# A change to a kernel

A Trainium2 kernel in raw Bass. Each change is traced through the code before it is run; then its result is given, and at the end why.

## The inputs

From the reference program:

~~~python
D_MODEL = 1024
BATCH = 1
SEQ = 512
DEPTH = 2
CHUNK = 64
Q_BLOCK = 128
N_MIXERS = 2
FOX_HEADS = 16
FOX_HEAD_DIM = D_MODEL // FOX_HEADS
HGRN_EXPAND = 128
HGRN_HEADS = D_MODEL // HGRN_EXPAND
HGRN_HEAD_DIM = HGRN_EXPAND
D_FF = -(-8 * D_MODEL // (3 * 256)) * 256
N_FOX = (DEPTH + 1) // 2
N_HGRN = DEPTH // 2
EPS = 1e-6
NORM_EPS = 1e-6
SB_HEADS = 8
SB_HEAD_DIM = 64
SB_WIDTH = SB_HEADS * SB_HEAD_DIM
POOL_WINDOWS = (2, 4, 8, 16)
POOL_GROUPS = len(POOL_WINDOWS)
POOL_WIDTH = D_MODEL - SB_WIDTH
POOL_GROUP_DIM = POOL_WIDTH // POOL_GROUPS
EVEN_IN_WIDTH = 3 * SB_WIDTH + POOL_WIDTH
EVEN_MIX_WIDTH = SB_WIDTH + POOL_WIDTH
GLA_HEADS = 4
GLA_KEY_WIDTH = D_MODEL // 2
GLA_VALUE_WIDTH = D_MODEL
GLA_KEY_DIM = GLA_KEY_WIDTH // GLA_HEADS
GLA_VALUE_DIM = GLA_VALUE_WIDTH // GLA_HEADS
GLA_GATE_RANK = 16
GLA_TAU = 16.0
ODD_IN_WIDTH = 2 * GLA_KEY_WIDTH + 2 * GLA_VALUE_WIDTH + GLA_GATE_RANK
FFN_HIDDEN = 2816
CONV_WIDTH = 3
N_EVEN = (DEPTH + 1) // 2
def setup_inputs(seed=0):
    out = dict(first_inputs(seed))
    for name, value in second_inputs(seed + 1).items():
        if name != "x":
            out[name + "_2"] = value
    return out
def setup_inputs(seed=0):
    import zlib
    import numpy as np
    out = dict(_drawn_inputs(seed))
    spreads = {}
    factors = {'hgrn_gnorm': 4.157,
     'mix_norm_even_2': 6.95,
     'sb_q_gain_2': 8.0,
     'sb_k_gain_2': 8.0,
     'mix_norm_odd_2': 5.328,
     'gla_b_a_2': 32.794,
     'gla_o_gain_2': 24.482,
     'ffn_norm_2': 5.411,
     'ffn_conv_b_2': 8.0}
    for name, (base, spread) in spreads.items():
        noise = np.random.default_rng([zlib.crc32(name.encode()), seed]).standard_normal(out[name].shape)
        drawn = base * np.exp(spread * noise) if base else spread * noise
        out[name] = __import__('jax').numpy.asarray(drawn.astype(out[name].dtype))
    for name, factor in factors.items():
        out[name] = (out[name] * factor).astype(out[name].dtype)
    return out
~~~

## The kernel

This version passes the check below. Parts that the changes do not touch are left out, as marked.

~~~python
from contextlib import ExitStack, contextmanager
import concourse.bass as bass
import numpy as np
from concourse import mybir
F32 = mybir.dt.float32
F32R = mybir.dt.float32r
U32 = mybir.dt.uint32
ACT = mybir.ActivationFunctionType
ALU = mybir.AluOpType
AX_X = mybir.AxisListType.X
P = 128
T = 512
TT = T // P
D = 1024
DT = D // P
FF = 2816
FT = FF // P
IN_UNIT = DT * P
# ... lines 19 to 21 left out
EPS = 1e-6
# ... lines 23 to 27 left out
SB_DIM = 64
# ... lines 29 to 53 left out
COL, _at = {}, 0
# ... lines 55 to 60 left out
    COL[_name] = _at
    _at += _n
N_COLS = _at
# ... lines 64 to 67 left out
PRE_SUM = [0, 2, 4, 6, 8, 9, 10, 11]
# ... lines 69 to 71 left out
def means_at(q):
    return q + 1 + min((q + 1) // 2, len(POST_SUM))
# ... lines 74 to 76 left out
MEAN_BANK = [3, 3, 3, 3, 7, 3, 7, 3]
VALUE_BANK = {0: (0, 4), 2: (0, 4), 4: (4,), 6: (4, 0)}
def build(nc, io, stop=8):
# ... lines 80 to 85 left out
    with ExitStack() as ctx:
        sems = {}
        SHARED = {
# ... lines 89 to 92 left out
            "gla_low": ("fx_logit", 1), "gla_gate_hi": ("fx_gate_hi", 1), "gla_gate": ("fx_gate", 2),
            "gla_min": ("fx_setup", 7), "gla_abs": ("fx_ls", 3),
        }
        def sem(name):
            name = SHARED.get(name, (name,))[0]
            if name not in sems:
                sems[name] = ctx.enter_context(nc.semaphore(name))
            return sems[name]
# ... lines 101 to 116 left out
        x_hi = fixed("x_hi", [P, DT, T], F32R)
        x_lo = fixed("x_lo", [P, DT, T], F32R)
# ... lines 119 to 123 left out
        cols = fixed("cols", [P, N_COLS])
        ident = fixed("ident", [P, P])
        ones = fixed("ones", [P, P])
        at_sq = place[0]
        sq = fixed("sq", [P, 2, T])
        sq_sum = fixed("sq_sum", [P, T])
        ln_ms = fixed("ln_ms", [P, T])
# ... lines 131 to 137 stand in the diff
        class Region:
            def __init__(self, tag):
                self.tag, self.at = tag, arena
            def take(self, name, shape, dt=F32, at=None):
                size = 4 * int(np.prod(shape[1:]))
                offset = self.at if at is None else at
                if at is None:
                    self.at += (size + 31) // 32 * 32
                    assert self.at <= arena_end, (self.tag, name, self.at - arena_end)
                t = nc.alloc_sbuf_tensor_at(f"{self.tag}_{name}", shape, dt, offset=offset)
                return t
        ps = [ctx.enter_context(nc.psum_tensor(f"bank{i}", [P, T], F32)) for i in range(8)]
# ... lines 150 to 163 left out
        def convert_act(act, slot, u, size):
            act.wait_ge(sem(f"raw_ready{slot % 2}"), 8 * (u - slot % 2) + 16)
            act.wait_ge(sem("unit_used"), u + 1)
            nc.scalar.activation(w_hi[:, slot, 0:size], raw[:, slot % 2, 0:size], ACT.Copy).then_inc(sem("hi_ready"), 1)
        def convert_dve(dve, slot, u, size):
            dve.wait_ge(sem("hi_ready"), u + 1)
            nc.vector.tensor_tensor(w_lo[:, slot, 0:size], raw[:, slot % 2, 0:size],
                                    w_hi[:, slot, 0:size].bitcast(F32), ALU.subtract).then_inc(sem("split_ready"), 1)
# ... lines 172 to 185 left out
        def mm3(out, w, x, first, last):
            nc.tensor.matmul(out, w[0], x[0], start=first, stop=False)
            nc.tensor.matmul(out, w[0], x[1], start=False, stop=False)
            return nc.tensor.matmul(out, w[1], x[0], start=False, stop=last)
        def pe_unit_k(slot, bank, ks):
            for k in ks:
                ins = mm3(ps[bank][:], [w[:, slot, k * P:(k + 1) * P] for w in (w_hi, w_lo)],
# ... lines 193 to 283 left out
        def pe_token_group(pe, s, name, b, bank, second):
            def product(k, tt, w_part, x_part, first, last, half=None):
                w = (w_hi, w_lo)[w_part][:, k // 2, 0:IN_UNIT].rearrange("p (n k x) -> p n k x", n=2, k=2)[:, :, k % 2, :]
                return nc.tensor.matmul(ps[bank + tt][:].rearrange("p (n x) -> p n x", n=2),
                                        (x_hi, x_lo)[x_part][:, k, tt * P:(tt + 1) * P], w, start=first, stop=last)
            pe_group(pe, s, u_of(name) + 4 * b, second, product, True)
        def pe_feature_group(pe, s, name, bank, second):
            def product(k, n, w_part, x_part, first, last, half=slice(0, T)):
                at = 256 * n + P * (k % 2)
                return nc.tensor.matmul(ps[bank + n][:, half], (w_hi, w_lo)[w_part][:, k // 2, at:at + P],
                                        (x_hi, x_lo)[x_part][:, k, half], start=first, stop=last)
# ... lines 295 to 299 left out
        def add_before(dve, s, i):
# ... lines 301 to 304 left out
                dve.wait_ge(sem("pre_added"), 7 * s + i - 1)
            so_far = sq[:, 0, :] if i == 1 else sq_sum[:]
            nc.vector.tensor_tensor(sq_sum[:], so_far, sq[:, i % 2, :], ALU.add).then_inc(sem("pre_added"), 1)
        def pe_means_before(pe, s):
            bank = MEAN_BANK[s]
            pe.wait_ge(sem("pre_added"), 7 * s + 7)
# ... lines 311 to 321 stand in the diff
            nc.scalar.activation(sq[:, i % 2, :], src, ACT.Square).then_inc(sem("post_square"), 1)
        def add_after(dve, s, i):
            if not 1 <= i <= DT - 2:
                return
            dve.wait_ge(sem("post_square"), DT * s + i + 1)
            if i >= 2:
                dve.wait_ge(sem("post_added"), 6 * s + i - 1)
            so_far = sq[:, 0, :] if i == 1 else sq_sum[:]
            nc.vector.tensor_tensor(sq_sum[:], so_far, sq[:, i % 2, :], ALU.add).then_inc(sem("post_added"), 1)
        POST_BANKS = ((1, 2), (7, 6)) * 2
        LAST_BANKS = ((3, 0), (2, 3)) * 2
        def pe_means_half(pe, s):
            pe.wait_ge(sem("post_added"), 6 * s + 6)
            pe.wait_ge(sem("y_ready"), DT * s + DT - 1)
            for bank, half in zip(POST_BANKS[s], HALVES):
                nc.tensor.matmul(ps[bank][:, half], ones[:], sq_sum[:, half], start=True, stop=False)
            pe.wait_ge(sem("post_half"), s + 1)
            nc.tensor.matmul(ps[POST_BANKS[s][0]][:, HALVES[0]], ones[:], sq[:, (DT - 1) % 2, HALVES[0]],
                             start=False, stop=True).then_inc(sem("ms_ready"), 1)
        def pe_means_after(pe, s):
            pe.wait_ge(sem("post_square"), DT * s + DT)
            nc.tensor.matmul(ps[POST_BANKS[s][1]][:, HALVES[1]], ones[:], sq[:, (DT - 1) % 2, HALVES[1]],
                             start=False, stop=True).then_inc(sem("ms_ready"), 1)
        def act_rstd(act, q, bank, cols_of=slice(0, T), before=0):
            count = means_at(q) - before
            act.wait_ge(sem("ms_ready"), count)
# ... lines 348 to 360 stand in the diff
        FIRST_COLS = 8 * DT
        def first_part(t, k):
            return t[:, 0, 0:IN_UNIT].rearrange("p (n k x) -> p n k x", n=2, k=2)[:, :, k, :]
        def first_hi(k):
            return nc.scalar.activation(first_part(w_hi, k), first_part(raw, k), ACT.Copy)
        def first_lo(k):
            return nc.vector.tensor_tensor(first_part(w_lo, k), first_part(raw, k), first_part(w_hi, k).bitcast(F32), ALU.subtract)
        def gained_half(s, i, half):
            g = PRE_GAIN[s] + i
            return nc.scalar.activation(x_hi[:, i, half], h[:, i, half], ACT.Copy, scale=cols[:, g:g + 1])
# ... lines 371 to 373 left out
        def low_half(i, s, half):
            g = PRE_GAIN[s] + i
            return nc.vector.scalar_tensor_tensor(x_lo[:, i, half], h[:, i, half], cols[:, g:g + 1],
                                                  x_hi[:, i, half].bitcast(F32), ALU.mult, ALU.subtract)
        def gained_lo(dve, s, i):
            g = PRE_GAIN[s] + i
            dve.wait_ge(sem("xt_hi"), DT * s + i + 1)
            nc.vector.scalar_tensor_tensor(x_lo[:, i, :], h[:, i, :], cols[:, g:g + 1], x_hi[:, i, :].bitcast(F32),
                                           ALU.mult, ALU.subtract).then_inc(sem("xt_ready"), 1)
        def act_enter(act, s, values=None, middle=None):
            unit = u_of(FIRST[s])
            conv = lambda e: convert_act(act, e % 4, unit + e, IN_UNIT)
# ... lines 386 to 421 left out
                for tt in (2, 3):
                    group_done(act, FIRST[s], 0, tt)
                    act_value(values(0, tt), ps[VALUE_BANK[s][0] + tt], None, "v_raw")
            conv(6)
            conv(7)
# ... lines 427 to 433 stand in the diff
            for tt in (2, 3):
                act.wait_ge(sem("v_raw"), s + tt - 1)
                out = values(0, tt)
                nc.scalar.activation(out, out, ACT.Copy, scale=rstd_col[:, tt:tt + 1]).then_inc(sem("tokens_out"), 1)
            if middle is not None:
                middle()
            for k in range(DT):
                act.wait_ge(sem("xn_ready"), DT * (s // 2) + k + 1)
                nc.scalar.activation(x_hi[:, k, :], xn[:, k, :], ACT.Copy).then_inc(sem("xhi_ready"), 1)
# ... lines 443 to 450 left out
        def act_value(out, bank, tt, done):
            src = bank[:].rearrange("p (a b) -> p a b", a=out.shape[1])
            if tt is None:
                nc.scalar.activation(out, src, ACT.Copy).then_inc(sem(done), 1)
            else:
                nc.scalar.activation(out, src, ACT.Copy, scale=rstd_col[:, tt:tt + 1]).then_inc(sem(done), 1)
        def dve_enter(dve, s, middle=None, second=None):
            unit = u_of(FIRST[s])
            split = lambda e: convert_dve(dve, e % 4, unit + e, IN_UNIT)
# ... lines 460 to 473 left out
            elif s <= 4:
# ... lines 475 to 477 left out
                def scaled(i, half=slice(0, T)):
                    nc.vector.tensor_tensor(y[:, i, half], y[:, i, half], rstd[:, half], ALU.mult).then_inc(sem("post_ready"), 1)
                def added(i, half=slice(0, T)):
                    return nc.vector.tensor_tensor(h[:, i, half], h[:, i, half], y[:, i, half], ALU.add)
                def low(n, i):
# ... lines 483 to 488 left out
                for n in (0, 1):
                    dve.wait_ge(sem("rstd_ready"), means_at(POST_SUM[r]) - 1 + n)
                    for i in range(HALF_TILES):
# ... lines 492 to 494 left out
                        if i:
                            low(n, i - 1)
                        elif n:
                            low(0, HALF_TILES - 1)
# ... lines 499 to 501 left out
                low(1, HALF_TILES - 1)
# ... lines 503 to 511 left out
                    add_before(dve, s, i)
            else:
                for e in range(3, 6):
                    split(e)
            split(6)
            split(7)
            if s % 2:
                return
# ... lines 520 to 525 stand in the diff
                else:
                    dve.wait_ge(sem("x_used"), 4 * (s // 2) + k // 2 + 1)
                g = PRE_GAIN[s] + k
                nc.vector.scalar_tensor_tensor(xn[:, k, :], h[:, k, :], cols[:, g:g + 1], rstd[:], ALU.mult,
                                               ALU.mult).then_inc(sem("xn_ready"), 1)
            normal(0)
            for k in range(DT):
# ... lines 533 to 537 left out
                nc.vector.tensor_tensor(x_lo[:, k, :], xn[:, k, :], x_hi[:, k, :].bitcast(F32),
                                        ALU.subtract).then_inc(sem("x_ready"), 1)
# ... lines 540 to 548 left out
        def last_act(act, s, u):
# ... lines 550 to 553 left out
            def copied(n, done):
                nc.scalar.activation(y[:, i, HALVES[n]], ps[LAST_BANKS[s][n]][:, HALVES[n]], ACT.Copy,
                                     scale=cols[:, g:g + 1]).then_inc(sem(done), 1)
# ... lines 557 to 570 left out
        def tile_act(act, s, i, bank, u):
            if s < 4 and i == DT - 1:
                last_act(act, s, u)
            elif s < 4:
# ... lines 575 to 577 left out
                nc.scalar.activation(y[:, i, :], ps[bank][:], ACT.Copy, scale=cols[:, g:g + 1]).then_inc(sem("y_ready"), 1)
# ... lines 579 to 582 left out
        def tile_dve(dve, s, i, bank, u):
# ... lines 584 to 590 left out
            nc.vector.tensor_tensor(h[:, i, :], h[:, i, :], ps[bank][:], ALU.add).then_inc(sem("h_ready"), 1)
# ... lines 592 to 602 left out
        def pe_ffn(pe, s):
# ... lines 604 to 607 left out
            def up_body(j, u, last):
                for c in range(4):
# ... lines 610 to 613 left out
                    elif c == 3:
                        pe.wait_ge(sem("ln_ready"), means_at(PRE_SUM[s]))
# ... lines 616 to 691 left out
        def act_ffn(act, s):
            f = s // 2
            act_enter(act, s)
            def up_body(j, u, last):
                for p in range(2):
# ... lines 697 to 704 left out
                    else:
                        m = FT * (f - 2) + ft
                        cb = COL[f"conv{f - 2}"]
                        for half, buf in enumerate((silu[:, p, :], conv_g[:])):
# ... lines 709 to 711 left out
                            nc.scalar.activation(buf, ps[up_bank(j, 2 * p + half)][:], ACT.Identity,
                                                 bias=cols[:, bass.ds(cb + 6 * FT + idx, 1)],
                                                 scale=cols[:, bass.ds(cb + 4 * FT + idx, 1)]).then_inc(sem("tap_ready"), 1)
# ... lines 715 to 720 left out
                    nc.scalar.activation(a_hi[:, ft, :], gated[:, p, :], ACT.Copy).then_inc(sem("ahi_ready"), 1)
# ... lines 722 to 730 left out
        def dve_ffn(dve, s):
            f = s // 2
            dve_enter(dve, s)
            dve.wait_ge(sem("rstd_ready"), means_at(PRE_SUM[s]))
            def low_part(ft, p):
                dve.wait_ge(sem("ahi_ready"), FT * f + ft + 1)
                nc.vector.tensor_tensor(a_lo[:, ft, :], gated[:, p, :], a_hi[:, ft, :].bitcast(F32),
                                        ALU.subtract).then_inc(sem("a_ready"), 1)
            def up_body(j, u, last):
                for p in range(2):
# ... lines 741 to 743 left out
                    def scale(half):
# ... lines 745 to 749 left out
                        nc.vector.tensor_tensor(bank[:], bank[:], rstd[:], ALU.mult).then_inc(sem("scaled"), 1)
                    def taps(half, buf):
# ... lines 752 to 755 left out
                        nc.vector.scalar_tensor_tensor(buf[:, 1:T], bank[:, 0:T - 1],
                                                       cols[:, bass.ds(cb + 2 * FT + idx, 1)], buf[:, 1:T],
                                                       ALU.mult, ALU.add).then_inc(sem("tap1_ready"), 1)
                        dve.wait_ge(sem("tap1_ready"), 2 * m + half + 1)
                        nc.vector.scalar_tensor_tensor(buf[:, 2:T], bank[:, 0:T - 2],
                                                       cols[:, bass.ds(cb + idx, 1)], buf[:, 2:T],
                                                       ALU.mult, ALU.add).then_inc(sem("conv_ready"), 1)
# ... lines 763 to 845 left out
        def dve_ahead_only(dve, name, lo=0, hi=None):
# ... lines 847 to 920 left out
        def values_pe(v, pt, bank=7):
# ... lines 922 to 1004 left out
        def act_fox(act):
            def gate_split():
                act.wait_ge(sem("cols_loaded"), 32)
                act.wait_ge(sem("gate_loaded"), 16)
                nc.scalar.activation(sixteens(gate_hi), gate_eight(), ACT.Copy).then_inc(sem("fx_gate_hi"), 1)
# ... lines 1010 to 1013 left out
            nc.scalar.activation(g_abs[:], ps[3][:], ACT.Abs, bias=b).then_inc(sem("fx_ls"), 1)
            act.wait_ge(sem("fx_ls"), 1)
            nc.scalar.activation(g_exp[:], g_abs[:], ACT.Exp, scale=-1.0).then_inc(sem("fx_ls"), 1)
            act.wait_ge(sem("fx_ls"), 2)
            nc.scalar.activation(g_abs[:], g_exp[:], ACT.Ln, bias=1.0).then_inc(sem("fx_ls"), 1)
# ... lines 1019 to 1024 left out
            def query(m):
                used(act, u0 + 2 * m)
                nc.scalar.activation(q_hi[:], ps[0][:], ACT.Copy, scale=0.125).then_inc(sem("fx_qh"), 1)
            def key(m):
                used(act, u0 + 2 * m + 1)
                nc.scalar.activation(k_hi[:], ps[1][:], ACT.Copy).then_inc(sem("fx_kh"), 1)
# ... lines 1031 to 1035 left out
            def turned(m, hd):
                wait(act, "fx_turned", 2 * m + hd + 1)
                for bank, at, n, to in FOX_PT_PARTS[hd]:
                    nc.scalar.activation(fpt[hd][:, to:to + n], ps[bank][:, at:at + n], ACT.Copy).then_inc(sem("fx_pt"), 1)
            def output(m):
                wait(act, "fx_pv", m + 1)
                nc.scalar.activation(mix_hi[:, m, :], ps[7][:], ACT.Copy).then_inc(sem("fx_outh"), 1)
# ... lines 1043 to 1060 left out
        def dve_fox(dve):
# ... lines 1062 to 1068 left out
            def gate_split():
                dve.wait_ge(sem("cols_loaded"), 32)
                dve.wait_ge(sem("fx_gate_hi"), 1)
                nc.vector.tensor_tensor(sixteens(gate_lo), gate_eight(), sixteens(gate_hi).bitcast(F32),
                                        ALU.subtract).then_inc(sem("fx_gate"), 2)
# ... lines 1074 to 1083 left out
                nc.vector.tensor_reduce(c_sel[:], odd, AX_X, ALU.add).then_inc(sem("fx_zero"), 1)
# ... lines 1085 to 1137 left out
            def normalise(m, hd):
# ... lines 1139 to 1141 left out
                for qt in range(TT):
                    sl = cols_of(qt)
# ... lines 1144 to 1171 left out
        def pool_fox(pool):
            for a in range(0, P, 16):
                rows, of = slice(a, a + 16), slice(a // 32 * 32, a // 32 * 32 + 16)
                for to, at, n in ((0, COL["fox_b"], 1), (1, COL["onehot"], FOX_HEADS)):
                    pool.dma_start(c_cols[rows, to:to + n], io["cols"][of, at:at + n], allow_slow_non_contiguous=True).then_inc(sem("fx_rows"), 16)
# ... lines 1177 to 1242 left out
        def pe_hgrn(pe):
# ... lines 1244 to 1262 left out
            def near(m):
                wait(pe, "hg_pr", 6 * m + 6)
                wait(pe, "hg_acc", 4 * m)
                for tt in range(TT):
                    sl = slice(tt * P, (tt + 1) * P)
# ... lines 1268 to 1280 left out
            def output(b):
# ... lines 1282 to 1286 left out
                for tt in range(TT):
                    sl = slice(tt * P, (tt + 1) * P)
# ... lines 1289 to 1362 left out
        def act_hgrn(act):
# ... lines 1364 to 1374 left out
            for p in range(HEADS + 3):
                m, b, o = p - 1, p - 2, p - 3
                proj, lev, out, norm = p < HEADS, 0 <= m < HEADS, 0 <= b < HEADS, 0 <= o < HEADS
                def level(l):
# ... lines 1379 to 1381 left out
                    elif lev:
# ... lines 1383 to 1385 left out
                        for tt in range(TT):
                            mid = tt * P + 63
                            nc.scalar.activation(lv[0][:, tt * P:mid + 1], hb[:, tt * P:mid + 1], ACT.Exp,
                                                 bias=hb[:, mid:mid + 1], scale=-1.0)
                        wait(act, "hg_neg", m + 1)
                        for tt in range(TT):
                            sl = slice(tt * P + 64, (tt + 1) * P)
# ... lines 1393 to 1435 left out
                def decayed():
                    if lev:
                        wait(act, "hg_kdt", m)
                        for tt in range(TT):
                            sl = slice(tt * P, (tt + 1) * P)
# ... lines 1441 to 1500 left out
        def dve_hgrn(dve):
# ... lines 1502 to 1529 left out
            def take(head, l):
                sc = scs[head % 2][:]
                wait(dve, "hg_acc", 4 * head + l - 1)
                if l == 4:
                    nc.vector.copy_predicated(tiles(sc), lv_mask[:, 3:4, :].to_broadcast([P, TT, P]),
                                              tiles(ps[6][:])).then_inc(sem("hg_acc"), 1)
                    return
                bank = ps[2 + l // 2][:, 256 * (l % 2):256 * (l % 2) + 256]
                y_ = 64 >> l
                out = sc.rearrange("p (t g x y) -> p t g x y", t=TT, x=2, y=y_)[:, :, :, 1, :]
                mask = lv_mask[:, l - 1:l, :].rearrange("p o (g x y) -> p o g x y", x=2, y=y_)[:, :, :, 1, :]
                nc.vector.copy_predicated(out, mask.to_broadcast([P, TT, 64 // y_, y_]),
                                          bank.rearrange("p (t g y) -> p t g y", t=TT, y=y_)).then_inc(sem("hg_acc"), 1)
            for p in range(HEADS + 3):
# ... lines 1544 to 1584 left out
                def states():
                    if out:
# ... lines 1587 to 1590 left out
                        for c in (1, 2):
                            wait(dve, "hg_st", 3 * b + c)
                            nc.vector.scalar_tensor_tensor(st[:, c, :], st[:, c - 1, :], decs[b % 2][:, c:c + 1],
                                                           ps[5][:, c * P:(c + 1) * P], ALU.mult, ALU.add).then_inc(sem("hg_st"), 1)
                def normed():
                    if norm:
                        wait(dve, "hg_rstd", 2 * o + 2)
                        g = COL["hgrn_norm"]
                        nc.vector.scalar_tensor_tensor(ho, ps[7][:], cols[:, g:g + 1], hr, ALU.mult, ALU.mult).then_inc(sem("hg_on"), 1)
# ... lines 1600 to 1611 left out
                if proj:
# ... lines 1613 to 1638 left out
                    nc.vector.tensor_scalar(hk[p % 2][:], sg1, lbt[:, 8, p:p + 1], lbt[:, 7, p:p + 1],
                                            ALU.mult, ALU.add).then_inc(sem("hg_k"), 1)
# ... lines 1641 to 1643 left out
                    nc.vector.tensor_tensor_scan(hb[:], scan_mask[:], sg0, 0.0, ALU.mult, ALU.add).then_inc(sem("hg_b"), 1)
# ... lines 1645 to 1664 left out
        def pool_hgrn(pool):
            used(pool, u_of("hgrn_v") - 1)
            nc.gpsimd.dma_start(lv_mask[:], io["lv_mask"]).then_inc(sem("hg_consts"), 16)
            nc.gpsimd.dma_start(scan_mask[:], io["scan_mask"]).then_inc(sem("hg_consts"), 16)
            for m in range(HEADS):
                wait(pool, "hg_b", m + 1)
                for l in range(1, LEVELS):
# ... lines 1672 to 1675 left out
                    nc.gpsimd.tensor_tensor(d_[:, :, 0, :], middle, b_[:, :, 0, :], ALU.subtract).then_inc(sem("hg_d"), 1)
                wait(pool, "hg_lv", 5 * m)
                v = lambda t: t.rearrange("p (g x) -> p g x", x=8)
                nc.gpsimd.tensor_tensor(v(near_q[:]), v(hb[:]), v(hb[:])[:, :, 3:4].to_broadcast([P, T // 8, 8]),
                                        ALU.subtract).then_inc(sem("hg_d"), 1)
# ... lines 1681 to 1828 left out
        def act_sb(act):
# ... lines 1830 to 1832 left out
            def raw_out(n, unit, bank):
# ... lines 1834 to 1837 left out
                nc.scalar.activation(qk_of(n)[:], ps[bank][:], ACT.Copy).then_inc(sem("sb_raw"), 1)
            def norm_ln(n):
                wait(act, "sb_ms", n + 1)
                nc.scalar.activation(factors[n], ps[NORM_BANK[n]][:], ACT.Ln, bias=SB_DIM * EPS if n % 2 == 0 else EPS,
                                     scale=1.0 if n % 2 == 0 else 1.0 / SB_DIM).then_inc(sem("sb_ln"), 1)
            def norm_exp(n):
                wait(act, "sb_ln", n + 1)
                nc.scalar.activation(factors[n], factors[n], ACT.Exp, scale=-0.5).then_inc(sem("sb_rstd"), 1)
            def pool_input(g, unit, bank):
                used(act, unit)
                nc.scalar.activation(px[:, g, :], ps[bank][:], ACT.Copy).then_inc(sem("sb_px"), 1)
# ... lines 1849 to 1857 left out
            def turned(m, hd):
                wait(act, "sb_turned", 2 * m + hd + 1)
                for bank, at, n, to in PT_PARTS[hd]:
                    nc.scalar.activation(s_fail[hd][:, to:to + n], ps[bank][:, at:at + n], ACT.Copy).then_inc(sem("sb_pt"), 1)
            def output(m):
                wait(act, "sb_pv", m + 1)
                nc.scalar.activation(mix_hi[:, m, :], ps[SB_VALUES[m]][:], ACT.Copy).then_inc(sem("sb_outh"), 1)
            def pool_scaled(n):
# ... lines 1866 to 1869 left out
                nc.scalar.activation(B[2], ps[1][:], ACT.Copy, scale=cols[:, c:c + 1]).then_inc(sem("sb_pscaled"), 1)
                wait(act, "sb_pscaled", n + 1)
                nc.scalar.activation(mix_hi[:, 4 + g, :], B[2], ACT.Copy).then_inc(sem("sb_phi"), 1)
# ... lines 1873 to 1942 left out
        def dve_sb(dve):
# ... lines 1944 to 1955 left out
            def pool_window(n):
# ... lines 1957 to 1964 left out
                for r in range(g + 1):
# ... lines 1966 to 1968 left out
                    nc.vector.tensor_tensor(dst[:, sh:T], src[:, sh:T], src[:, 0:T - sh], ALU.add).then_inc(sem("sb_window"), 1)
# ... lines 1970 to 1975 left out
                nc.vector.tensor_tensor(px[:, g, 0:16], dst[:, 0:16], px[:, g, 0:16], ALU.subtract).then_inc(sem("sb_pooled"), 1)
            def pool_low(n):
                g = POOL_ORDER[n]
                wait(dve, "sb_phi", n + 1)
                nc.vector.tensor_tensor(mix_lo[:, 4 + g, :], B[2], mix_hi[:, 4 + g, :].bitcast(F32),
                                        ALU.subtract).then_inc(sem("sb_pool_out"), 1)
# ... lines 1982 to 1988 left out
            def remaining(m, heads=(0, 1)):
                for g, (hd, tiles, _) in enumerate(SB_GROUPS):
# ... lines 1991 to 1994 left out
                    for qt in tiles:
                        n = P * (qt + 1)
                        rev = s_fail[hd][:, cols_of(qt)][:, ::-1]
                        nc.vector.tensor_tensor_scan(rev, rev, s_zero[:, 0:n], 1.0, ALU.mult, ALU.add).then_inc(sem("sb_cum"), 1)
# ... lines 1999 to 2005 left out
            def output(m):
                wait(dve, "sb_outh", m + 1)
                nc.vector.tensor_tensor(mix_lo[:, m, :], ps[SB_VALUES[m]][:], mix_hi[:, m, :].bitcast(F32),
                                        ALU.subtract).then_inc(sem("sb_out"), 1)
            for n in range(4):
                group_done(dve, "sb_qk", 0, n)
                nc.vector.tensor_tensor(qk_of(n)[:], ps[n][:], rstd[:], ALU.mult).then_inc(sem("sb_scaled"), 1)
# ... lines 2013 to 2044 left out
        def pool_sb(pool):
            used(pool, u_of("sb_v") - 1)
            for part, (to, of) in enumerate(((ROWS, ROWS), (ROWS, ROWS[::-1]))):
                for i, name in enumerate(("ident", "negmask_strict")):
                    if part:
                        for a, b in zip(to, of):
                            nc.gpsimd.dma_start(s_mask_raw[a, 2 + i, :], io[name][b, :]).then_inc(sem("sb_consts"), 16)
                    else:
                        nc.gpsimd.dma_start(s_mask_raw[:, i, :], io[name]).then_inc(sem("sb_consts"), 16)
            for dst, name in ((s_block, "block_ones"), (p_inv, "pool_inv"), (pool_w, "pool_w")):
                nc.gpsimd.dma_start(dst[:], io[name]).then_inc(sem("sb_consts"), 16)
# ... lines 2056 to 2066 left out
        gst = ga.take("st", [P, NCH, 2 * P])
        ga.at = at_st + 24 * 1024
        gdec = ga.take("dec", [P, NCH])
        g_ssq = ga.take("ssq", [P, TT])
        g_rs = ga.take("rs", [P, TT])
        g_tokens = (2, 7)
# ... lines 2073 to 2084 stand in the diff
            wait(pe, "gla_gate", 1)
# ... lines 2086 to 2099 stand in the diff
            pe.wait_ge(sem("gates_out"), 14)
            wait(pe, "gla_min", 4)
            u0 = u_of("gla_qk")
            def out_ready(e, k):
                wait(e, "gla_out", k + 1)
            def part(c, ks):
# ... lines 2106 to 2127 left out
            def turn_back(o):
                wait(pe, "gla_scaled", TT * o + TT)
                for vt in range(2):
                    for t in range(TT):
                        ins = nc.tensor.transpose(ps[g_tokens[vt]][:, t * P:(t + 1) * P], g_on[:, t, vt * P:(vt + 1) * P], ident[:])
# ... lines 2133 to 2164 left out
            part(0, [4, 5])
            turn_back(3)
            part(1, [4, 5])
            part(2, [4, 5])
            part(3, [0, 1, 2, 3, 4, 5])
            pe_out(pe, 6, "gla_out", out_ready, GLA_OUT)
# ... lines 2171 to 2177 stand in the diff
            def decays():
                for i in range(4):
                    wait(act, "gla_logit", 4)
                    c = COL["gla_b"] + i
                    nc.scalar.activation(g_ls[:, i, :], ps[4 + i][:], ACT.Abs, bias=cols[:, c:c + 1]).then_inc(sem("gla_abs"), 1)
                wait(act, "gla_abs", 4)
                nc.scalar.activation(g_ls[:], g_ls[:], ACT.Exp, scale=-1.0).then_inc(sem("gla_exp"), 1)
                wait(act, "gla_exp", 1)
                nc.scalar.activation(g_ls[:], g_ls[:], ACT.Ln, bias=1.0).then_inc(sem("gla_ln"), 1)
            act_gates(act, "gla_r", ggate, decays)
            u0, u_out = u_of("gla_qk"), u_of("gla_out")
            for p in range(GLA_HEADS + 2):
                m, o = p - 1, p - 2
                proj, mix, norm = p < GLA_HEADS, 0 <= m < GLA_HEADS, 0 <= o < GLA_HEADS
                if mix:
                    wait(act, "gla_kdt", m + 1)
                    wait(act, "gla_ds", 8 * m)
                    nc.scalar.activation(gkd[:], ps[6][:].rearrange("p (t c) -> p t c", t=TT), ACT.Copy).then_inc(sem("gla_kdh"), 1)
# ... lines 2196 to 2199 left out
                if norm:
                    for vt in range(2):
                        wait(act, "gla_on", 2 * o + vt + 1)
                        nc.scalar.activation(mix_hi[:, 2 * o + vt, :], B[2 + vt], ACT.Copy).then_inc(sem("gla_outh"), 1)
                if mix and not proj:
                    ahead(convert_act, act, "gla_out", 1, u_out + 1, False)
                if proj:
                    used(act, u0 + 2 * p)
                    wait(act, "gla_o", 8 * (p - 1))
                    nc.scalar.activation(gqs[p % 2][:], ps[0][:], ACT.Copy, scale=float(P) ** -0.5).then_inc(sem("gla_q"), 1)
                    ahead(convert_act, act, "gla_qk", 2 * (p % 2) + 1, u0 + 2 * p + 1, p >= GLA_HEADS - 2)
                    wait(act, "gla_diff", p + 1)
                    nc.scalar.activation(B[0], B[1], ACT.Exp, scale=1.0 / GLA_TAU).then_inc(sem("gla_decay"), 1)
                    wait(act, "gla_st", 8 * p)
                    nc.scalar.activation(gdec[:], gcum[:, p, :].rearrange("p (g x) -> p g x", x=CHUNK)[:, :, CHUNK - 1],
                                         ACT.Exp, scale=1.0 / GLA_TAU).then_inc(sem("gla_dec"), 1)
                if mix:
# ... lines 2217 to 2222 left out
                    nc.scalar.activation(g_rs[:], g_ssq[:], ACT.Ln, bias=EPS, scale=1.0 / 256).then_inc(sem("gla_rstd"), 1)
                    wait(act, "gla_rstd", 2 * m + 1)
                    nc.scalar.activation(g_rs[:], g_rs[:], ACT.Exp, scale=-0.5).then_inc(sem("gla_rstd"), 1)
                    wait(act, "gla_rstd", 2 * m + 2)
                    for t in range(TT):
                        nc.scalar.activation(g_on[:, t, :], ps[g_tokens[t // 2]][:, (t % 2) * 256:(t % 2 + 1) * 256], ACT.Copy,
                                             scale=g_rs[:, t:t + 1]).then_inc(sem("gla_scaled"), 1)
            act_out(act, 6, "gla_out", GLA_OUT)
# ... lines 2231 to 2237 stand in the diff
                wait(dve, "gla_abs", i + 1)
                c = COL["gla_b"] + i
                nc.vector.tensor_scalar(gcum[:, i, :], ps[4 + i][:], cols[:, c:c + 1], 0.0, ALU.add, ALU.min).then_inc(sem("gla_min"), 1)
            dve_ahead_only(dve, "gla_r", 1, 2)
            wait(dve, "gla_min", 4)
            wait(dve, "gla_ln", 1)
            for i in range(4):
                nc.vector.tensor_tensor(g_ls[:, i, :], gcum[:, i, :], g_ls[:, i, :], ALU.subtract).then_inc(sem("gla_la"), 1)
            dve_ahead_only(dve, "gla_r", 2, 3)
            for i in range(4):
                wait(dve, "gla_la", i + 1)
                nc.vector.tensor_tensor_scan(gcum[:, i, :], g_scan[:], g_ls[:, i, :], 0.0, ALU.mult, ALU.add).then_inc(sem("gla_cum"), 1)
# ... lines 2250 to 2254 left out
            for p in range(GLA_HEADS + 2):
# ... lines 2256 to 2261 left out
                def normed():
                    for vt in range(2):
                        wait(dve, "gla_back", 2 * o + vt + 1)
                        wait(dve, "gla_out", 2 * (o - 1) + vt + 1)
                        g = COL["gla_norm"] + vt
                        nc.vector.scalar_tensor_tensor(B[2 + vt], ps[g_tokens[vt]][:], cols[:, g:g + 1], ggate[:, 2 * o + vt, :],
# ... lines 2268 to 2270 left out
                if mix:
                    wait(dve, "gla_dec", m + 1)
                    for c in range(NCH):
# ... lines 2274 to 2279 left out
                        else:
                            wait(dve, "gla_st", 8 * m + c)
                            nc.vector.scalar_tensor_tensor(gst[:, c, :], gst[:, c - 1, :], gdec[:, c:c + 1], ds_, ALU.mult,
                                                           ALU.add).then_inc(sem("gla_st"), 1)
                if norm and proj:
                    normed()
                if proj:
# ... lines 2287 to 2289 left out
                    nc.vector.tensor_tensor(v(B[1]), cum[:, :, CHUNK - 1:CHUNK].to_broadcast([P, NCH, CHUNK]), cum,
                                            ALU.subtract).then_inc(sem("gla_diff"), 1)
                if norm:
                    for vt in range(2):
                        wait(dve, "gla_outh", 2 * o + vt + 1)
                        nc.vector.tensor_tensor(mix_lo[:, 2 * o + vt, :], B[2 + vt], mix_hi[:, 2 * o + vt, :].bitcast(F32),
                                                ALU.subtract).then_inc(sem("gla_out"), 1)
# ... lines 2297 to 2302 left out
                    nc.vector.tensor_tensor(B[1], ps[1][:], B[0], ALU.mult).then_inc(sem("gla_kd"), 1)
            dve_out(dve, 6, "gla_out", GLA_OUT)
        def pool_gla(pool):
            used(pool, u_of("gla_v") - 1)
            nc.gpsimd.dma_start(g_scan[:], io["scan_mask"]).then_inc(sem("gla_consts"), 16)
            gate_columns = io["gla_gate"].rearrange("p (k c) -> p k c", k=DT)[:, :, 0:32]
# ... lines 2309 to 2315 stand in the diff
        block = ctx.enter_context(nc.Block())
        TOKEN_PHASES = ("fox_v", "hgrn_v", "sb_v", "gla_v")
        def token_unit(sp, src, b, c, slot):
            at = (c % 2) * 512
            w = src[4 * b + c // 2:4 * b + 4:2, :, at:at + 512].rearrange("n p x -> p n x")
            return sp.dma_start(raw[:, slot, 0:IN_UNIT].rearrange("p (n x) -> p n x", n=2), w)
# ... lines 2322 to 2324 left out
        def feature_unit(sp, src, c, slot):
            w = src[0:4, :, 256 * c:256 * (c + 1)].rearrange("n p x -> p n x")
            return sp.dma_start(raw[:, slot, 0:IN_UNIT].rearrange("p (n x) -> p n x", n=4), w)
        @block.sync
        def _(sp):
            def fetch(name, i):
# ... lines 2331 to 2334 left out
                src = io["w_" + name] if name != "sb_mix" else io[MIXED[i][0]][MIXED[i][1]]
# ... lines 2336 to 2344 left out
            def tile(i):
                sp.dma_start(h[:, i, :], io["x"][i]).then_inc(sem(f"h_loaded{i}"), 16)
            first = io["w_fox_v"][0:4:2, :, 0:512].rearrange("n p x -> p n x")
            for k, done in enumerate(("first_raw", "raw_ready0")):
                at = slice(256 * k, 256 * k + 256)
                if k:
                    sp.wait_ge(sem("first_raw"), 16)
                sp.dma_start(raw[:, 0, 0:IN_UNIT].rearrange("p (n x) -> p n x", n=2)[:, :, at],
                             first[:, :, at]).then_inc(sem(done), 16)
                if k == 0:
                    sp.dma_start(cols[:, 0:FIRST_COLS], io["cols"][:, 0:FIRST_COLS]).then_inc(sem("cols_loaded"), 16)
# ... lines 2356 to 2366 left out
            sp.dma_start(cols[:, FIRST_COLS:N_COLS], io["cols"][:, FIRST_COLS:]).then_inc(sem("cols_loaded"), 16)
            for dst, name in ((ones[:], "ones"), (ident[:], "ident"), (f_mask[:], "negmask")):
                sp.dma_start(dst, io[name]).then_inc(sem("consts_loaded"), 16)
            sp.dma_start(gate_raw[:], io["fox_gate"]).then_inc(sem("gate_loaded"), 16)
            for name in order:
# ... lines 2372 to 2379 left out
                def loaded(j):
                    for slot in range(2):
                        i = 2 * j + slot
                        sp.wait_ge(sem("split_ready"), ph.first + i - 1)
                        sp.dma_start(raw[:, slot, 0:ph.size], io["w_" + name][i]).then_inc(sem(f"raw_ready{slot}"), 16)
                repeat(sp, plain // 2, ph.count // 2, loaded)
            for i in range(DT):
                sp.wait_ge(sem("h_ready"), 8 * (stop - 1) + i + 1)
                sp.dma_start(io["out"][i], h[:, i, :]).then_inc(sem("out_stored"), 16)
# ... lines 2389 to 2495 left out
def program(nc, arrays, stop=8):
    io = {n: nc.dram_tensor(f"in_{n}", a.shape, mybir.dt.from_np(a.dtype), kind="ExternalInput").ap()
          for n, a in arrays.items()}
    io["out"] = nc.dram_tensor("out_h", (DT, P, T), F32, kind="ExternalOutput").ap()
# ... lines 2500 to 2508 left out
~~~

## The check

Each version is built for the chip and then run in the instruction-level simulator with its race detector on. The run must end, and the outputs must be finite and agree with the reference within bounds. A version can fail by a data race, a semaphore race, a deadlock, NaN or inf, wrong values, a read of memory that it has not written, or a refusal by the build. The simulator fills memory that was never written with NaN and refuses most reads of bytes that still belong to an earlier tile. The race detector takes semaphore waits and drains, with what follows from them, as order. Queue order serves between TensorE's matmuls and transposes, except in the row-tile case below; on another engine it does not order a compute instruction's write after an earlier compute instruction's read, whatever the distance. It also counts as data races, when nothing orders them, two engines on one PSUM bank and 32-partition quadrant, reads included; two matmuls from different row tiles of one tiling mode into one bank and quadrant; and two Pool instructions in which different Q7 cores both read or both write the same 16 partitions, the cores being counted from each operand's start partition. A wait on an engine's compute instruction covers its earlier compute instructions. Most reads of SBUF or PSUM bytes last written under another tensor's name are refused, padding included.

## Change 1, to the kernel above

~~~diff
--- before.py
+++ after.py
@@ -131,7 +131,6 @@
         rstd = fixed("rstd", [P, T])
         gated = fixed("gated", [P, 2, T], at=at_sq)
         silu = fixed("silu", [P, 2, T], at=at_sq + 8 * T)
-        ln_col = cols[:, COL["ln_col"]:COL["ln_col"] + TT]
         rstd_col = cols[:, COL["rstd_col"]:COL["rstd_col"] + TT]
         arena = (place[0] + LINE - 1) // LINE * LINE
         arena_end = nc.sbuf_usable_end
@@ -311,11 +310,6 @@
             if s % 2 == 0:
                 pe.wait_ge(sem("v_raw"), s + 2)
             nc.tensor.matmul(ps[bank][:], ones[:], sq_sum[:], start=True, stop=True).then_inc(sem("ms_ready"), 1)
-            if s % 2 == 0:
-                for tt in range(TT):
-                    ins = nc.tensor.matmul(ps[bank - 1][:, tt:tt + 1], sq_sum[:, tt * P:(tt + 1) * P], ones[:, 0:1],
-                                           start=True, stop=True)
-                ins.then_inc(sem("col_ms"), 1)
         def square_after(act, s, i, src):
             if i >= 2:
                 act.wait_ge(sem("post_added"), 6 * s + max(1, i - 2))
@@ -348,13 +342,11 @@
             nc.scalar.activation(ln_ms[:, cols_of], ps[bank][:, cols_of], ACT.Ln, bias=EPS, scale=1.0 / D).then_inc(sem("ln_ready"), 1)
             act.wait_ge(sem("ln_ready"), count)
             nc.scalar.activation(rstd[:, cols_of], ln_ms[:, cols_of], ACT.Exp, scale=-0.5).then_inc(sem("rstd_ready"), 1)
-        def act_rstd_columns(act, s):
-            n = s // 2 + 1
-            act.wait_ge(sem("col_ms"), n)
-            nc.scalar.activation(ln_col, ps[MEAN_BANK[s] - 1][:, 0:TT], ACT.Ln, bias=EPS, scale=1.0 / D).then_inc(sem("col_ln"), 1)
-            act.wait_ge(sem("col_ln"), n)
-            nc.scalar.activation(rstd_col, ln_col, ACT.Exp, scale=-0.5).then_inc(sem("col_rstd"), 1)
-            act.wait_ge(sem("col_rstd"), n)
+        def dve_rstd_columns(s):
+            for tt in range(TT):
+                sl = slice(tt * P, (tt + 1) * P)
+                nc.vector.tensor_tensor_reduce(ln_ms[:, sl], rstd[:, sl], ident[:], 1.0, 0.0, ALU.mult, ALU.add,
+                                               rstd_col[:, tt:tt + 1]).then_inc(sem("col_rstd"), 1)
         def gained_hi(act, s, i):
             g = PRE_GAIN[s] + i
             nc.scalar.activation(x_hi[:, i, :], h[:, i, :], ACT.Copy, scale=cols[:, g:g + 1]).then_inc(sem("xt_hi"), 1)
@@ -427,7 +419,7 @@
             act_rstd(act, PRE_SUM[s], MEAN_BANK[s])
             if s % 2:
                 return
-            act_rstd_columns(act, s)
+            act.wait_ge(sem("col_rstd"), TT * (s // 2 + 1))
             for tt in (0, 1):
                 group_done(act, FIRST[s], 0, tt)
                 act_value(values(0, tt), ps[VALUE_BANK[s][0] + tt], tt, "tokens_out")
@@ -520,6 +512,7 @@
             if middle is not None:
                 middle()
             dve.wait_ge(sem("rstd_ready"), means_at(PRE_SUM[s]))
+            dve_rstd_columns(s)
             def normal(k):
                 if k % 2:
                     used(dve, unit + 4 + k // 2)
@@ -2073,12 +2066,13 @@
         G = Region("gla_setup"); G.at = at_st
         g_raw = G.take("raw", [P, IN_UNIT])
         g_hi = G.take("hi", [P, IN_UNIT], F32R)
-        g_lo = G.take("lo", [P, IN_UNIT], F32R)
         a_low = G.take("a_low", [P, T])
         w_a2 = G.take("w_a2", [P, T])
         g_scan = G.take("scan_mask", [P, T])
         assert G.at <= at_st + 24 * 1024
-        GLA_CONSTS = 16 * 9
+        GLA_CONSTS = 16 * 13
+        def gate_pairs(t):
+            return t[:].rearrange("p (g o c) -> p g o c", o=2, c=16)
         def pe_gla(pe):
             pe_token_group(pe, 6, "gla_v", 0, 4, False)
             pe_token_group(pe, 6, "gla_v", 1, 0, True)
@@ -2086,14 +2080,14 @@
             pe.wait_ge(sem("tokens_out"), 24)
             for k in range(DT):
                 pe.wait_ge(sem("x_ready"), DT * 3 + k + 1)
-                ins = mm3(ps[7][:], [x[:, k * P:(k + 1) * P] for x in (g_hi, g_lo)], [x_hi[:, k, :], x_lo[:, k, :]],
-                          k == 0, k == DT - 1)
+                nc.tensor.matmul(ps[7][:], g_hi[:, k * P:(k + 1) * P], x_hi[:, k, :], start=k == 0, stop=False)
+                ins = nc.tensor.matmul(ps[7][:], g_hi[:, k * P:(k + 1) * P], x_lo[:, k, :], start=False, stop=k == DT - 1)
             ins.then_inc(sem("gla_low"), 1)
             pe.wait_ge(sem("tokens_out"), 28)
             def logits():
                 wait(pe, "gla_alow", 1)
                 for i in range(4):
-                    rows = slice(32 * i, 32 * i + 16)
+                    rows = slice(32 * i, 32 * i + 32)
                     nc.tensor.matmul(ps[4 + i][:], w_a2[rows, i * P:(i + 1) * P], a_low[rows, :], start=True,
                                      stop=True).then_inc(sem("gla_logit"), 1)
             pe_gates(pe, 6, "gla_r", 8, logits)
@@ -2171,7 +2165,8 @@
         def act_gla(act):
             def gate_split():
                 wait(act, "gla_consts", GLA_CONSTS)
-                nc.scalar.activation(g_hi[:], g_raw[:], ACT.Copy).then_inc(sem("gla_gate_hi"), 1)
+                nc.scalar.activation(gate_pairs(g_hi), gate_pairs(g_raw)[:, :, 0:1, :].to_broadcast([P, IN_UNIT // 32, 2, 16]),
+                                     ACT.Copy).then_inc(sem("gla_gate_hi"), 1)
             act_enter(act, 6, lambda b, tt: gv[:, 2 * b:2 * b + 2, tt, :], gate_split)
             wait(act, "gla_low", 1)
             nc.scalar.activation(a_low[:], ps[7][:], ACT.Copy).then_inc(sem("gla_alow"), 1)
@@ -2231,7 +2226,8 @@
         def dve_gla(dve):
             def gate_split():
                 wait(dve, "gla_gate_hi", 1)
-                nc.vector.tensor_tensor(g_lo[:], g_raw[:], g_hi[:].bitcast(F32), ALU.subtract).then_inc(sem("gla_gate"), 1)
+                low = gate_pairs(g_hi)[:, :, 1, :]
+                nc.vector.tensor_tensor(low, gate_pairs(g_raw)[:, :, 0, :], low.bitcast(F32), ALU.subtract).then_inc(sem("gla_gate"), 1)
             dve_enter(dve, 6, gate_split)
             dve_ahead_only(dve, "gla_r", 0, 1)
             for i in range(4):
@@ -2309,7 +2305,8 @@
             for i in range(4):
                 nc.gpsimd.dma_start(g_raw[:].rearrange("p (k c) -> p k c", k=DT)[:, :, 32 * i:32 * i + 32],
                                     gate_columns).then_inc(sem("gla_consts"), 16)
-                nc.gpsimd.dma_start(w_a2[32 * i:32 * i + 16, :], io["w_a2"]).then_inc(sem("gla_consts"), 16)
+                for a in (32 * i, 32 * i + 16):
+                    nc.gpsimd.dma_start(w_a2[a:a + 16, :], io["w_a2"]).then_inc(sem("gla_consts"), 16)
         CONST_DMAS = 16 * 3
         SUB = {0: (pe_fox, act_fox, dve_fox, pool_fox), 2: (pe_hgrn, act_hgrn, dve_hgrn, pool_hgrn),
                4: (pe_sb, act_sb, dve_sb, pool_sb), 6: (pe_gla, act_gla, dve_gla, pool_gla)}
~~~

### Trace

1. The hunks, in order.
- `ln_col` is dropped; `rstd_col`, four columns of `cols`, stays.
- `pe_means_before` loses four one-column matmuls into `ps[bank - 1]` and their `col_ms` increment.
- `act_rstd_columns` (`col_ms`, `col_ln`, `col_rstd`) is replaced by `dve_rstd_columns`: four `tensor_tensor_reduce` over `rstd` and `ident`, elementwise output in `ln_ms`, accumulator in `rstd_col`, `col_rstd` +1 each.
- `act_enter` waits `col_rstd >= TT * (s // 2 + 1)` at the old call's place.
- `dve_enter` calls `dve_rstd_columns(s)` after `middle()` and the `rstd_ready` wait.
- GLA setup: `g_lo` is removed, `GLA_CONSTS` becomes 16*13, and `gate_pairs` is added.
- `pe_gla`: two matmuls per k into `ps[7]`; the logits use 32 rows.
- `act_gla` and `dve_gla` gate splits write interleaved halves of `g_hi`.
- `pool_gla`: `w_a2` is loaded to eight 16-row blocks.

2. Are the new column values right? `ones.T @ sq_sum` places the same sum on every partition, so `rstd[p, t]` does not depend on p. For tt=0, `rstd[:, 0:128]` times `ident` summed along the row leaves `rstd[p, p]`. For tt=3 it leaves `rstd[p, 384 + p]`. These are the per-token factors that `act_value` applies with `rstd_col[:, tt:tt + 1]`, and adding zeros leaves the finite value intact.

3. Are the operands legal and written? `rstd`, `ln_ms`, `ident` and `rstd_col` are full-partition SBUF operands starting in quadrant 0, so the Trainium skill's differing-quadrant hazard does not arise. `rstd` is covered by `dve.wait_ge(sem("rstd_ready"), means_at(PRE_SUM[s]))`. `ident` shares `consts_loaded` with `ones` (three loads, `CONST_DMAS = 48`). The mean matmul reads `ones` before `ms_ready`, and `rstd_ready` follows it. PE's own wait for the constants is in lines left out.

4. Is overwriting `ln_ms` ordered against ACT? The Exp that reads `ln_ms` carries the `rstd_ready` increment DVE waits for, so that read precedes DVE's write. The next Ln into `ln_ms` comes on ACT after `act.wait_ge(sem("col_rstd"), ...)`. The counts are 4, 8, 12 and 16 for s=0, 2, 4 and 6, with four increments at each entry. On counts alone the wait is exact.

5. The removed block: `col_ms` was waited for only by the removed ACT function, and `col_ln` only inside it. No printed wait on either name remains.

6. Where does the ACT wait sit relative to what DVE needs first? ACT's program at an even entry reads, in order:
- `act_rstd(act, PRE_SUM[s], MEAN_BANK[s])`
- `act.wait_ge(sem("col_rstd"), TT * (s // 2 + 1))`
- values for tt = 0, 1
- rescaling for tt = 2, 3
- `if middle is not None: middle()`
- the `xhi_ready` copies.

DVE's program at the same entry reads:
- `if middle is not None: middle()`
- `dve.wait_ge(sem("rstd_ready"), ...)`
- `dve_rstd_columns(s)`
- the `xn` writes.

The question is whether DVE's `middle()` needs something from ACT's `middle()`.

7. Take s=6, whose calls are printed. ACT is called as `act_enter(act, 6, lambda b, tt: ..., gate_split)`, so ACT's middle is the `gate_split` that waits for `GLA_CONSTS` and increments `gla_gate_hi`. DVE is called as `dve_enter(dve, 6, gate_split)`, whose middle begins `wait(dve, "gla_gate_hi", 1)`.
- ACT finishes `act_rstd` and stops at `col_rstd >= 4 * (3 + 1) = 16`. The three earlier entries supply 12.
- The missing four come from `dve_rstd_columns(6)`, which DVE reaches only after its `gate_split`.
- DVE's `gate_split` stands at `gla_gate_hi`, which ACT increments only beyond the `col_rstd` wait.

Each engine's queue is in order, so neither wait can be passed. ACT waits on DVE and DVE on ACT.

8. Could an earlier increment satisfy DVE's wait? `SHARED` maps `"gla_gate_hi": ("fx_gate_hi", 1)`. The underlying semaphore already holds 1 from fox, and the second entry, 1, reads as the base, which makes the GLA threshold 2. The body of `wait` is left out. With no base, DVE could start before ACT's GLA split and read unwritten or racing `g_hi`, so the base reading is the consistent one. The second increment is ACT's at s=6 and lies behind the blocked wait.

9. Could it stop earlier, at s=0? Fox has the same pair. ACT's `gate_split` increments `fx_gate_hi`, and DVE's waits `dve.wait_ge(sem("fx_gate_hi"), 1)` with no earlier producer. If both are passed as `middle`, ACT stops at `col_rstd >= 4` while DVE stops at `fx_gate_hi >= 1`. The calls to `act_enter` and `dve_enter` for fox are left out, so only s=6 rests on printed lines. The kind of failure is the same either way.

10. Did the old text have this cycle? ACT waited for `col_ms` from PE, then for its own `col_ln` and `col_rstd`. None of that required DVE to have passed its middle. PE's means needed `pre_added`, which DVE issues before `middle()`. The edge from ACT to DVE's later work is new.

11. The GLA gate hunks. `IN_UNIT` = 1024, so `gate_pairs` has shape [128, 32, 2, 16]. The source `[:, :, 0:1, :]` broadcast to [128, 32, 2, 16] matches the destination. ACT writes the rounded high part to both halves, and DVE overwrites half 1 with raw minus high after `gla_gate_hi`, each element onto its own address. With column = 128k + 32i + 16o + c, output rows 32i to 32i+15 hold high·x and the next sixteen hold low·x.

12. `a_low` rows 32i to 32i+31 against `w_a2` rows, now duplicated at 32i and 32i+16, sum high and low through the same second matrix. The row start 32i stays a legal row tile, K=32. The low·x_lo product is additionally included, a tiny improvement. Constant loads: 1 `g_scan` + 4 `g_raw` + 8 `w_a2` = 13, which agrees with `16 * 13`. Each w_a2 DMA covers 16 distinct partitions, and all 128 rows are written. Space shrinks by the removal of `g_lo`.

13. Weighing. Values, counts, operand placement and the gate packing hold. The one fault is the cycle in steps 6 to 8: ACT at `col_rstd` ahead of its `middle()`, DVE at the gate-high wait inside its own `middle()` ahead of `dve_rstd_columns`. It depends on no timing, so it should occur on every schedule, at s=6 at the latest and probably already at s=0. No race or wrong value found above comes ahead of it. The forecast is a deadlock.

Verdict before the run: it deadlocks (chance of passing: 4 in 100).

### Result

The version deadlocked.

~~~text
DeadlockException: Deadlock detected!
simulate(): machine quiescent with 5 timeline(s) still parked — deadlock:
  Core 0: DVE waits for ACT, ACT waits for DVE.
  The program has branches, so an instruction said to be still to come may never run.
  Core 0: DVE is stuck at I-13389 (EventSemaphore, just before kernel.py:1065): fx_gate_hi (Sem202) is 0 and must be >= 1. ACT I-10196 (Activation, kernel.py:1002) would add 1, but comes 6 instructions after I-10186, where ACT is stuck; 1 more instruction would add to it.
  Core 0: ACT is stuck at I-10186 (EventSemaphore, just before kernel.py:448): col_rstd (Sem201) is 0 and must be >= 4. DVE I-17155 (ISA, kernel.py:348) would add 1, but comes 15 instructions after I-13389, where DVE is stuck; 15 more instructions would add to it.
  Core 0: PL is stuck at I-16866 (DMACopy, kernel.py:1660): unit_used (Sem117) is 12 and must be >= 96. PE I-1063 (Matmult, kernel.py:188) would add 1, but comes 49 instructions after I-1006, where PE is stuck; 247 more instructions would add to it.
  Core 0: SP is stuck at I-17001 (FusedRegOps, just before kernel.py:2381): split_ready (Sem108) is 8 and must be >= 9. DVE I-13434 (TensorTensor, kernel.py:169) would add 1, but comes 33 instructions after I-13389, where DVE is stuck; 263 more instructions would add to it.
  Core 0: PE is stuck at I-1006 (EventSemaphore, just before kernel.py:186): fx_gate (Sem128) is 0 and must be >= 2. DVE I-13390 (TensorTensor, kernel.py:1065) would add 2, but comes 1 instruction after I-13389, where DVE is stuck; 1 more instruction would add to it.
~~~

## Trying a fix

Step 9 of the trace names this cycle at s=0, by the mechanism of steps 6 and 7: ACT is stuck at `col_rstd` 0 of 4, DVE at `fx_gate_hi` 0 of 1. Moving DVE's column reduction ahead of its `middle()` breaks it and keeps ACT's order.

~~~diff
--- before.py
+++ after.py
@@ -510,8 +510,8 @@
             if s % 2:
                 return
+            dve.wait_ge(sem("rstd_ready"), means_at(PRE_SUM[s]))
+            dve_rstd_columns(s)
             if middle is not None:
                 middle()
-            dve.wait_ge(sem("rstd_ready"), means_at(PRE_SUM[s]))
-            dve_rstd_columns(s)
             def normal(k):
                 if k % 2:
~~~

ACT reached `col_rstd` past `act_rstd` while DVE stood in `middle()`, so `rstd_ready` needs nothing from that middle and DVE can supply the four increments first. Counts stay 4, 8, 12, 16. At s=0 `rstd_col` is now written before DVE's `cols_loaded` wait, but the old ACT write also preceded ACT's, and `rstd_ready` carries ACT's order. The left-out calls at s=2 and 4 and the untested gate packing remain risks; a pass is likely. Chance of passing: 80 in 100.

The patched version passed the check.

The run confirms that with the patch the cycle is gone at every even entry and that the gate packing passes with the rest; the patched version was not run on a chip. The patch cures the fault and keeps the whole change. Moving ACT's `middle()` ahead of its `col_rstd` wait would also break the cycle at s=0 and s=6; that was not run, and the calls at s=2 and 4 are left out. The forecast's order of the column writes and the gate splits' `cols_loaded` waits agrees with the message, but what orders the load of those columns of `cols` before the writes stands in lines left out.

## Why change 1 failed

The rule comes from the code: each engine passes its waits in program order, so a producer must not stand behind a wait that its consumer releases only later. Before the change PE and ACT computed the columns, and the sums they read needed only DVE work issued before its `middle()`.

A chip would hang too: the Trainium skill's page on debugging hangs lists an unsatisfiable set of semaphore waits as a cause (not run).

The trace in hindsight. The forecast of a deadlock was right. Steps 6 and 7 decided it by comparing the two engines' orders around `middle()`. Step 9 left s = 0 open because fox's calls are left out; the message settles it there. Step 7's instance at s = 6 follows from printed lines once step 8's base is granted, but the failing run never reached it; the patched version passes through that entry. Step 8's base of 1 for the shared semaphore rested on the left-out body of `wait`, and the message does not show that base.

To carry over. When a result moves from one engine to another, list for both engines, in program order, every wait and callback around the new producer and its consumer, the first entry included. Check that the producer does not sit behind a wait, inside a callback or not, that needs, directly or through another engine, something the consumer's engine issues only after its new wait.
